# A change to a kernel

A Trainium2 kernel in raw Bass. Each change is traced through the code before it is run; then its result is given, and at the end why.

## The inputs

From the reference program:

~~~python
D_MODEL = 1024
BATCH = 1
SEQ = 256
DEPTH = 1
HEAD_DIM = 64
S5_CH = D_MODEL // 4
S5_GROUP = 16
S5_NGROUPS = S5_CH // S5_GROUP
S5_STATE = 64
S5_DT_MIN = 1e-3
S5_DT_MAX = 1e-1
MOBA_HEADS = D_MODEL // 128
MOBA_W = MOBA_HEADS * HEAD_DIM
MOBA_BLOCK = 256
MOBA_TOPK = 3
MOBA_QCHUNK = 32
ROPE_THETA = 500000.0
ROPE_DIMS = HEAD_DIM // 4
RET_HEADS = D_MODEL // 256
RET_W = RET_HEADS * HEAD_DIM
RET_CHUNK = 128
RET_ANGLE_BASE = 10000.0
MIX_W = S5_CH + MOBA_W + RET_W
SPLIT_SIZES = (S5_CH, MOBA_W, MOBA_W, MOBA_W, RET_W, RET_W, RET_W, RET_W)
IN_W = sum(SPLIT_SIZES)
SPLIT_POINTS = tuple(sum(SPLIT_SIZES[:i + 1]) for i in range(len(SPLIT_SIZES) - 1))
PEER_KEYS = 128
PEER_EXPERTS = PEER_KEYS * PEER_KEYS
PEER_HEADS = 8
PEER_TOPK = 16
PEER_QDIM = 128
PEER_CHUNK = 128
EPS = 1e-6
kernel_name = 'hymba_s5_moba_retnet_peer'
_drawn_inputs = setup_inputs
def setup_inputs(seed: int = 0) -> dict:
    key = jax.random.key(seed)
    ks = jax.random.split(key, 24)
    L, D, f32 = DEPTH, D_MODEL, jnp.float32
    nrm = lambda k, shp, sc: jax.random.normal(k, shp, f32) * sc
    gain = lambda k, n: 1.0 + 0.02 * jax.random.normal(k, (L, n), f32)
    return {
        'x': jax.random.normal(ks[0], (BATCH, SEQ, D), f32),
        'norm1_g': gain(ks[1], D),
        'w_in': nrm(ks[2], (L, D, IN_W), D ** -0.5),
        's5_lam_re': -0.5 + nrm(ks[3], (L, S5_NGROUPS, S5_STATE), 0.01),
        's5_lam_im': math.pi * jnp.arange(S5_STATE, dtype=f32) + nrm(ks[4], (L, S5_NGROUPS, S5_STATE), 0.01),
        's5_log_dt': jax.random.uniform(ks[5], (L, S5_NGROUPS), f32, math.log(S5_DT_MIN), math.log(S5_DT_MAX)),
        's5_b_re': nrm(ks[6], (L, S5_NGROUPS, S5_STATE, S5_GROUP), (2 * S5_GROUP) ** -0.5),
        's5_b_im': nrm(ks[7], (L, S5_NGROUPS, S5_STATE, S5_GROUP), (2 * S5_GROUP) ** -0.5),
        's5_c_re': nrm(ks[8], (L, S5_NGROUPS, S5_GROUP, S5_STATE), (2 * S5_STATE) ** -0.5),
        's5_c_im': nrm(ks[9], (L, S5_NGROUPS, S5_GROUP, S5_STATE), (2 * S5_STATE) ** -0.5),
        's5_d': nrm(ks[10], (L, S5_CH), 1.0),
        's5_w_glu': nrm(ks[11], (L, S5_CH, S5_CH), S5_CH ** -0.5),
        'moba_q_g': gain(ks[12], HEAD_DIM),
        'moba_k_g': gain(ks[13], HEAD_DIM),
        'mix_out_g': gain(ks[14], MIX_W),
        'w_out': nrm(ks[15], (L, MIX_W, D), 0.5 * MIX_W ** -0.5),
        'norm2_g': gain(ks[16], D),
        'peer_w_q': nrm(ks[17], (L, D, PEER_HEADS * PEER_QDIM), D ** -0.5),
        'peer_sub_keys': nrm(ks[18], (L, PEER_HEADS, 2, PEER_KEYS, PEER_QDIM // 2), (PEER_QDIM // 2) ** -0.5),
        'peer_u': nrm(ks[19], (L, PEER_EXPERTS, D), D ** -0.5),
        'peer_v': nrm(ks[20], (L, PEER_EXPERTS, D), D ** -0.5),
    }
def setup_inputs(seed=0):
    import zlib
    import numpy as np
    out = dict(_drawn_inputs(seed))
    spreads = {}
    factors = {'norm1_g': 3.977,
     's5_lam_re': 64.0,
     's5_lam_im': 28.024,
     's5_log_dt': 32.68,
     's5_b_re': 38.528,
     's5_b_im': 39.912,
     's5_c_re': 40.104,
     's5_c_im': 40.216,
     'moba_q_g': 8.0,
     'moba_k_g': 8.0,
     'mix_out_g': 6.727,
     'norm2_g': 8.0,
     'peer_w_q': 4.113,
     'peer_sub_keys': 4.102,
     'peer_u': 4.575,
     'peer_v': 4.104}
    for name, (base, spread) in spreads.items():
        noise = np.random.default_rng([zlib.crc32(name.encode()), seed]).standard_normal(out[name].shape)
        drawn = base * np.exp(spread * noise) if base else spread * noise
        out[name] = __import__('jax').numpy.asarray(drawn.astype(out[name].dtype))
    for name, factor in factors.items():
        out[name] = (out[name] * factor).astype(out[name].dtype)
    return out
~~~

## The kernel

This version passes the check below. Parts that the changes do not touch are left out, as marked.

~~~python
from contextlib import ExitStack
import numpy as np
import concourse.bass as bass
from concourse import mybir
F32 = mybir.dt.float32
F32R = mybir.dt.float32r
U32 = mybir.dt.uint32
ALU = mybir.AluOpType
ACT = mybir.ActivationFunctionType
AX = mybir.AxisListType
P = 128
S = 256
TT = S // P
D = 1024
KC = D // P
EPS = 1e-6
S5_CH, S5_GROUP, S5_STATE = 256, 16, 64
S5_NG = S5_CH // S5_GROUP
S5_T = S5_NG * S5_STATE // P
S5_C = S5_CH // P
SEG = P
SEG_LOG = 7
HD = 64
MH, MW = 8, 512
RH, RW = 4, 256
ROPE = HD // 4
SCALE = HD ** -0.5
MASKED = -1e30
NKEY = 128
EXPERTS = NKEY * NKEY
PH, PK = 8, 16
HK = PH * PK
NT = EXPERTS // P
CHUNK = 512
W_SLOTS = 3
TAIL = 4 * KC
UN = 4
TURNS = NT // UN
HALF = D // 2
GT = 4
G_TURN0 = TURNS - S // GT // UN
EXP_TURN, ROUTE_TURN = 12, 14
LOWEST = -3e38
TWO_PI = 2 * np.pi
# ... lines 45 to 49 left out
EXP_C = [1 / 40320, 1 / 5040, 1 / 720, 1 / 120, 1 / 24, 1 / 6, 0.5, 1.0]
ROUND = 1.5 * 2.0 ** 23
PI_LOW = 3.1415925
V_G1, V_G2, V_GM = 0, 8, 16
V_LR, V_LI, V_LDT = 24, 32, 40
V_D = 48
V_GQK = 50
V_N = V_GQK + 2 * HD
C_ID, C_IOTA = 0, P
C_N = 2 * P
C_RC = 0
C_RS = C_RC + TT * (ROPE // 2)
C_TC = C_RS + TT * (ROPE // 2)
C_TS = C_TC + TT * (HD // 2)
ROT_N = C_TS + TT * (HD // 2)
class Chain:
    def __init__(self, eng, sem):
        self.eng, self.sem, self.n = eng, sem, 0
    def did(self, ins):
        self.n += 1
        ins.then_inc(self.sem, 1)
    def settle(self):
        self.eng.wait_ge(self.sem, self.n)
def build(nc, x, w_in, vecs, consts, rots, decay, mask, s5_b, s5_c, w_glu, w_out, w_q, keys, u_t, v, out, spill):
    with ExitStack() as ctx:
        def sb(name, shape, dt=F32):
            return ctx.enter_context(nc.sbuf_tensor(name, shape, dt))
        def sem(name):
            return ctx.enter_context(nc.semaphore(name))
# ... lines 79 to 83 left out
        h_hi = sb("h_hi", [P, KC, S], F32R)
        h_lo = sb("h_lo", [P, KC, S], F32R)
        raw = sb("raw", [P, UN, D])
        w_hi = sb("w_hi", [P, 4, HALF], F32R)
        w_lo = sb("w_lo", [P, 4, HALF], F32R)
# ... lines 89 to 93 left out
        ps = ctx.enter_context(nc.psum_tensor("ps", [P, 8, 512], F32))
# ... lines 95 to 98 left out
        def take(n):
            a = cursor[0]
            cursor[0] += n
            assert cursor[0] <= S * NKEY, cursor[0]
            return arena[:, a:a + n]
        w_ring = [take(KC * CHUNK).rearrange("p (k n) -> p k n", k=KC) for _ in range(W_SLOTS)]
        hT = take(KC * S).rearrange("p (k t) -> p k t", k=KC)
# ... lines 106 to 139 left out
        u_tok = rawf[:, 512:1024].rearrange("p (t d) -> p t d", t=TT)
# ... lines 141 to 152 left out
        w_in_sem = [sem(f"weights_in{i}") for i in range(W_SLOTS)]
        keys_in = sem("keys_in")
        dve_steps, act_steps, pool_steps = sem("dve_steps"), sem("act_steps"), sem("pool_steps")
        sumsq_x, var_ready, std_ready, xn_ready = sem("sumsq_x"), sem("var_ready"), sem("std_ready"), sem("xn_ready")
        rx_ready = sem("rstd_x_ready")
        t_psum, hT_ready = sem("transposes_in_psum"), [sem("hT_ready_a"), sem("hT_ready_v")]
        expo_ready, mag_ready = sem("exponent_ready"), sem("mag_ready")
        ang_ready, trig_ready = sem("angles_ready"), sem("trig_ready")
        bb_ready, bT_psum, bT_ready = sem("bb_ready"), sem("bT_in_psum"), sem("bT_ready")
        u_psum, u_tok_ready, uT_psum, u_ready = sem("u_in_psum"), sem("u_tok_ready"), sem("u_t_in_psum"), sem("u_ready")
        bu_psum, bu_used, drive_ready = sem("bu_in_psum"), sem("bu_used"), sem("drive_ready")
        proj_psum, proj_ready = sem("proj_in_psum"), sem("proj_ready")
# ... lines 165 to 176 left out
        th_ready, tl_ready = sem("transposed_high_ready"), sem("transposed_low_ready")
        pq_ready, sc_psum, sc_ready = sem("pq_ready"), sem("keys_scores_in_psum"), sem("keys_scores_ready")
        raw_in = [sem(f"raw_in{i}") for i in range(UN)]
        hi_ready, lo_ready = sem("hi_ready"), sem("lo_ready")
        half_used = sem("half_used")
# ... lines 182 to 191 left out
        V = nc.vector
        A = nc.scalar
        def cols(off, n):
            return vec[:, off:off + n]
        def sm(off, n):
            return small[:, off:off + n]
        o = [0]
        def tiny(n):
            a = sm(o[0], n)
            o[0] += n
            assert o[0] <= 512, o[0]
            return a
# ... lines 204 to 214 left out
        W_N = len(w_src)
# ... lines 216 to 227 left out
        def _(sp):
# ... lines 229 to 233 left out
            for n in range(W_N):
                if n == 2:
                    sp.dma_start(rot, rots).then_inc(consts_in, 16)
                    sp.dma_start(rawf[:, 2816:3328], s5_c).then_inc(consts_in, 16)
                    sp.dma_start(glu_s, w_glu.rearrange("(c p) n -> p c n", p=P)).then_inc(consts_in, 16)
                    sp.dma_start(mask_s, mask).then_inc(consts_in, 16)
                    sp.dma_start(decay_s, decay).then_inc(consts_in, 16)
                old = n - W_SLOTS
                if old == 0:
                    sp.wait_ge(u_psum, 1)
                elif 0 < old <= 5:
                    sp.wait_ge(proj_psum, TT * old)
                elif old > 5:
                    sp.wait_ge(lo_ready, KC * (old - 5))
                width = w_src[n].shape[1]
                sp.dma_start(w_ring[n % W_SLOTS][:, :, 0:width],
                             w_src[n].rearrange("(k p) n -> p k n", p=P)).then_inc(w_in_sem[n % W_SLOTS], 16)
            def load_tile(weights, tile, s):
                sp.dma_start(raw[:, s, :], weights[tile]).then_inc(raw_in[s], 16)
            sp.wait_ge(mix_ready, 1)
            for s in range(UN):
                load_tile(u_t, s, s)
            sp.wait_ge(lo_ready, 2 * KC)
            sp.dma_start(keys_s, keys).then_inc(keys_in, 16)
            def keys_turn(t, weights, nxt, store):
                for s in range(UN):
                    sp.wait_ge(lo_ready, TAIL + 8 * t + 2 * s + 2)
                    load_tile(weights, nxt + s, s)
                    if store and s % 2:
                        sp.wait_ge(act_ready, UN * t + s + 1)
                        sp.dma_start(spill[2 * t + s // 2], acts[:, s - 1:s + 1, :].rearrange("p a t -> p (a t)"))\
                            .then_inc(spilled[s // 2], 16)
# ... lines 266 to 285 left out
        def _(pe):
            def chunk_in(n):
                pe.wait_ge(w_in_sem[n % W_SLOTS], 16 * (n // W_SLOTS + 1))
                return w_ring[n % W_SLOTS]
            def transpose_rows(src, loaded=None):
                for t in range(TT):
                    if loaded:
                        pe.wait_ge(loaded[t], 16)
                    for k in range(KC):
                        mm = pe.transpose(ps[:, k // 2, (k % 2) * S + t * P:(k % 2) * S + (t + 1) * P],
                                          src[:, t, k * P:(k + 1) * P], ident)
                        if t == TT - 1 and k % 2:
                            mm.then_inc(t_psum, 1)
            def keep_warm(operand, bank, n):
                for _ in range(n):
                    pe.matmul(ps[:, bank, 0:P], operand, operand, start=True, stop=True)
            def project(n, t):
                w = chunk_in(n)
                if n >= 3:
                    pe.wait_ge(proj_ready, 2 * (n - 3) + t + 1)
                for k in range(KC):
                    mm = pe.matmul(ps[:, 2 * ((n - 1) % 2) + t, :], hT[:, k, t * P:(t + 1) * P], w[:, k, :],
                                   start=(k == 0), stop=(k == KC - 1))
                mm.then_inc(proj_psum, 1)
            def drive(c):
                for r in range(2):
                    for j in range(4):
                        mm = pe.matmul(ps[:, 4 + j, r * S:(r + 1) * S],
                                       bT[32 * j:32 * j + 32, r * 2 + c, :], uT[32 * j:32 * j + 32, c, :],
                                       start=True, stop=True)
                mm.then_inc(bu_psum, 1)
            pe.wait_ge(zeros_ready, 1)
            keep_warm(mv[:, 0, 0:P], 7, 9)
            pe.wait_ge(con_in, 16)
            transpose_rows(xs, x_in)
            w = chunk_in(0)
            for t in range(TT):
                for k in range(KC):
                    if t == 0:
                        pe.wait_ge(hT_ready[k // 4], k % 4 + 1)
                    mm = pe.matmul(ps[:, 4, t * S5_CH:(t + 1) * S5_CH], hT[:, k, t * P:(t + 1) * P], w[:, k, 0:S5_CH],
                                   start=(k == 0), stop=(k == KC - 1))
            mm.then_inc(u_psum, 1)
            project(1, 0)
            pe.wait_ge(u_tok_ready, TT)
            for c in range(S5_C):
                for t in range(TT):
# ... lines 333 to 337 left out
                    mm = pe.transpose(ps[:, 6, (r * 2 + c) * P:(r * 2 + c + 1) * P],
                                      bb[:, r, 4 * c:4 * c + 4, :].rearrange("p j c -> p (j c)"), ident)
            mm.then_inc(bT_psum, 1)
            project(1, 1)
            pe.wait_ge(u_ready, 1)
            pe.wait_ge(bT_ready, 1)
            drive(0)
            project(2, 0)
            pe.wait_ge(bu_used, 1)
            drive(1)
            project(2, 1)
            project(3, 0)
            project(3, 1)
            pe.wait_ge(bu_used, 2)
            pe.wait_ge(rot_ready, 2)
            for a in range(2):
# ... lines 354 to 390 left out
            def turn(bank, blocks):
                for h, src in enumerate(blocks):
                    mm = pe.transpose(ps[:, bank, h * P:(h + 1) * P], src, ident)
                mm.then_inc(pT_psum, 1)
# ... lines 395 to 448 left out
                pe.matmul(ps[:, 5, c], att1[:, g, 0:P], mv[:, 0, c], start=True, stop=False)
                mm = pe.matmul(ps[:, 5, c], att1[:, g, P:S], mv[:, 1, c], start=False, stop=True)
            mm.then_inc(o_psum, 1)
            def halves_product(dst, pairs, first, last):
                for i, (s_hi, s_lo, m_hi, m_lo) in enumerate(pairs):
                    end = last and i == len(pairs) - 1
                    pe.matmul(dst, s_hi, m_hi, start=first and i == 0, stop=False)
                    pe.matmul(dst, s_hi, m_lo, start=False, stop=False)
                    mm = pe.matmul(dst, s_lo, m_hi, start=False, stop=end)
                return mm
            keep_warm(ident, 7, 16)
            pe.wait_ge(mix_ready, 1)
            transpose_rows(ymix)
            for n in range(2):
                for k in range(KC):
                    if n == 0:
                        pe.wait_ge(th_ready, k + 1)
                        pe.wait_ge(tl_ready, k + 1)
                    pe.wait_ge(lo_ready, KC * n + k + 1)
                    for t in range(TT):
                        r = slice(t * P, (t + 1) * P)
                        mm = halves_product(ps[:, 4 + 2 * n + t, :],
# ... lines 471 to 476 left out
            for n in range(2):
                for k in range(KC):
                    if n == 0:
                        pe.wait_ge(th_ready, KC + k + 1)
                        pe.wait_ge(tl_ready, KC + k + 1)
                    pe.wait_ge(lo_ready, KC * (2 + n) + k + 1)
                    for h in range(4):
                        c = slice(h * P, (h + 1) * P)
                        mm = halves_product(ps[:, 4 * (1 - n) + h, 0:S],
# ... lines 486 to 488 left out
            def key_scores(t):
                for h in range(PH):
                    for c in range(2):
                        r = slice(HD * c, HD * (c + 1))
                        mm = pe.matmul(ps[:, 4 + 2 * c + h // 4, (h % 4) * NKEY:(h % 4 + 1) * NKEY],
                                       pqT[r, h, t * P:(t + 1) * P], keys_s[r, h, :], start=True, stop=True)
                mm.then_inc(sc_psum, 1)
            def keys_turn(t, groups=None, first=False, first_group=False):
                for s in range(UN):
                    if not (first and s < 2):
                        pe.wait_ge(act_ready, UN * t + s - 1)
                    for h in range(2):
                        pe.wait_ge(lo_ready, TAIL + 8 * t + 2 * s + h + 1)
                        slot = 2 * (s % 2) + h
                        pairs = [(w_hi[:, slot, k * P:(k + 1) * P], w_lo[:, slot, k * P:(k + 1) * P],
                                  h_hi[:, 4 * h + k, :], h_lo[:, 4 * h + k, :]) for k in range(4)]
                        halves_product(ps[:, s % 2, 0:S], pairs, h == 0, h == 1).then_inc(half_used, 1)
                    if groups is not None:
                        g = groups + s
                        pe.wait_ge(hot_ready, g + 1)
                        if not (first_group and s < 2):
                            pe.wait_ge(group_done, g - 1)
                        for q in range(GT):
                            mm = pe.matmul(ps[:, 4 + 2 * (s % 2) + q // 2, (q % 2) * 2 * NKEY:(q % 2 + 1) * 2 * NKEY],
                                           hot_j[:, s % 2, q, :], hot_gate[:, s % 2, q].rearrange("p a i -> p (a i)"),
                                           start=True, stop=True)
                        mm.then_inc(group_psum, 1)
# ... lines 516 to 553 left out
        def rotation(src, heads, m, cos, sin, scratch):
            views = []
            for t in range(TT):
                x_ = src[:, t, 0:heads * HD].rearrange("p (h d) -> p h d", d=HD)
                size = heads * m
                ta, tb = (scratch[:, (2 * t + i) * size:(2 * t + i + 1) * size].rearrange("p (h d) -> p h d", h=heads)
                          for i in range(2))
                co, si = (rot[:, o_ + t * m:o_ + (t + 1) * m].unsqueeze(1).to_broadcast([P, heads, m]) for o_ in (cos, sin))
                views.append((x_[:, :, 0:m], x_[:, :, m:2 * m], co, si, ta, tb))
            return views
        @block.vector
        def _(dve):
# ... lines 566 to 568 left out
            def step(ins):
                did(ins)
                settle()
            def tt(out_, a, b, op):
                return V.tensor_tensor(out_, a, b, op)
            def rstd_from(sums_, n, width, dst=rstd):
                V.tensor_scalar(std[:, 0:n], sums_, 1.0 / width, EPS, ALU.mult, ALU.add).then_inc(var_ready, 1)
                n_var[0] += 1
                dve.wait_ge(std_ready, n_var[0])
                return V.reciprocal(dst[:, 0:n], std[:, 0:n])
# ... lines 579 to 588 left out
                step(V.scalar_tensor_tensor(dt, dt, c_, rest, ALU.add, ALU.mult))
            step(V.scalar_tensor_tensor(dt, dt, 1.0, power, ALU.add, ALU.mult))
            tt(expo, cols(V_LR, 8), dt, ALU.mult).then_inc(expo_ready, 1)
            for k in range(4, KC):
                dve.wait_ge(t_psum, k // 2 + 1)
                V.tensor_scalar(hT[:, k, :], ps[:, k // 2, (k % 2) * S:(k % 2 + 1) * S], cols(V_G1 + k, 1), None,
                                ALU.mult).then_inc(hT_ready[1], 1)
            dve.wait_ge(sumsq_x, TT)
            rstd_from(ss_x, TT, D, rx).then_inc(rx_ready, 1)
            lr, li = cols(V_LR, 8), cols(V_LI, 8)
# ... lines 599 to 666 left out
            def head_rms(a):
                dve.wait_ge(qk_sq, a + 1)
                d_ = slice(16 * a, 16 * a + 16)
                step(V.tensor_reduce(sums[:, d_].rearrange("p (t h) -> p t h", t=TT),
                                     mv.rearrange("p t (h d) -> p t h d", d=HD), AX.X, ALU.add))
                rstd_from(sums[:, d_], 16, HD, qk_rstd[:, d_]).then_inc(qk_rstd_ready, 1)
# ... lines 673 to 689 left out
            def scans(g, init):
                for j in range(S5_T):
                    for z, z0 in ((zr, z0r), (zi, z0i)):
                        zs = z[:, j, g * SEG:(g + 1) * SEG]
                        did(V.tensor_tensor_scan(zs, mag[:, j:j + 1].to_broadcast([P, SEG]), zs,
                                                 z0[:, j:j + 1] if init else 0.0, ALU.mult, ALU.add))
                settle()
# ... lines 697 to 708 left out
            def rotate_back(c):
                js = slice(4 * c, 4 * c + 4)
                did(tt(seg(xr[:, js]), seg(zr[:, js]), phase(pc, js), ALU.mult))
                did(tt(seg(tmp1), seg(zi[:, js]), phase(pS, js), ALU.mult))
                settle()
                did(tt(xr[:, js], xr[:, js], tmp1, ALU.subtract))
                did(tt(seg(zr[:, js]), seg(zr[:, js]), phase(pS, js), ALU.mult))
                did(tt(seg(zi[:, js]), seg(zi[:, js]), phase(pc, js), ALU.mult))
                settle()
                did(tt(zi[:, js], zi[:, js], zr[:, js], ALU.add))
                settle()
# ... lines 720 to 799 left out
                    ins.then_inc(mix_ready, 1)
                else:
                    did(ins)
            def transposed_low(gain, n):
                for k in range(KC):
                    dve.wait_ge(th_ready, n * KC + 2 * (k // 2) + 2)
                    V.scalar_tensor_tensor(h_lo[:, k, :], ps[:, k // 2, (k % 2) * S:(k % 2 + 1) * S], cols(gain + k, 1),
                                           h_hi[:, k, :].bitcast(F32), ALU.mult, ALU.subtract).then_inc(tl_ready, 1)
            transposed_low(V_GM, 0)
            for n in range(2):
                dve.wait_ge(half_used, KC * (n + 1))
                for t in range(TT):
                    c = slice(CHUNK * n, CHUNK * (n + 1))
                    tt(xs[:, t, c], xs[:, t, c], ps[:, 4 + 2 * n + t, :], ALU.add).then_inc(sum2_ready, 1)
            dve.wait_ge(sumsq_2, 4)
            step(tt(ss_x, ss_2[:, 0:2], ss_2[:, 2:4], ALU.add))
            step(rstd_from(ss_x, TT, D))
            V.tensor_scalar(xn[:, 0, :], xs[:, 0, :], rstd[:, 0:1], None, ALU.mult).then_inc(xn_ready, 1)
            transposed_low(V_G2, 1)
            def best(dst, where, src, scratch):
                for d_, s_ in zip(dst, src):
                    did(V.max(d_[:, 0:8], s_))
                settle()
                for d_, w_, s_, x_ in zip(dst, where, src, scratch):
                    did(V.max_index(w_[:, 0:8], d_[:, 0:8], s_))
                    did(V.match_replace(x_, d_[:, 0:8], s_, LOWEST))
                settle()
                for d_, x_ in zip(dst, scratch):
                    did(V.max(d_[:, 8:16], x_))
                settle()
                for d_, w_, x_ in zip(dst, where, scratch):
                    did(V.max_index(w_[:, 8:16], d_[:, 8:16], x_))
                settle()
# ... lines 833 to 870 left out
            def group_out(g, b):
                dve.wait_ge(group_high, g + 1)
                parts = ps[:, 4 + 2 * b:6 + 2 * b, :].rearrange("p b (t a i) -> p (b t) a i", t=2, a=2)
                tt(routing[:, bass.ds(g * GT, GT), :], routing[:, bass.ds(g * GT, GT), :], parts[:, :, 1, :],
                   ALU.add).then_inc(group_done, 1)
# ... lines 876 to 921 left out
        def _(act):
# ... lines 923 to 925 left out
            def root(n):
                n_std[0] += 1
                act.wait_ge(var_ready, n_std[0])
                A.activation(std[:, 0:n], std[:, 0:n], ACT.Sqrt).then_inc(std_ready, 1)
            def slice_high(n, k):
                m = KC * n + k
                if k == 0:
                    act.wait_ge(w_in_sem[(6 + n) % W_SLOTS], 16 * ((6 + n) // W_SLOTS + 1))
                if m >= 4:
                    act.wait_ge(half_used, m - 3)
                A.activation(w_hi[:, m % 4, :], w_ring[(6 + n) % W_SLOTS][:, k, :], ACT.Copy).then_inc(hi_ready, 1)
            def transposed_high(gain, n):
                for k in range(KC):
                    act.wait_ge(t_psum, 4 * (n + 1) + k // 2 + 1)
                    A.activation(h_hi[:, k, :], ps[:, k // 2, (k % 2) * S:(k % 2 + 1) * S], ACT.Copy,
                                 scale=cols(gain + k, 1)).then_inc(th_ready, 1)
            for t in range(TT):
                act.wait_ge(x_in[t], 16)
                if t:
                    act.wait_ge(sumsq_x, t)
                A.activation(xn[:, t, :], xs[:, t, :], ACT.Square, accum_out=ss_x[:, t:t + 1]).then_inc(sumsq_x, 1)
            act.wait_ge(params_in, 32)
            for k in range(4):
                act.wait_ge(t_psum, k // 2 + 1)
                A.activation(hT[:, k, :], ps[:, k // 2, (k % 2) * S:(k % 2 + 1) * S], ACT.Copy,
                             scale=cols(V_G1 + k, 1)).then_inc(hT_ready[0], 1)
            root(TT)
            act.wait_ge(expo_ready, 1)
            A.activation(mag, expo, ACT.Exp).then_inc(mag_ready, 1)
            act.wait_ge(ang_ready, 1)
            did(A.activation(s1, ang, ACT.Sin))
            settle()
            A.activation(c1, half, ACT.Sin).then_inc(trig_ready, 1)
            act.wait_ge(rx_ready, 1)
            act.wait_ge(u_psum, 1)
            for t in range(TT):
                A.activation(u_tok[:, t, :], ps[:, 4, t * S5_CH:(t + 1) * S5_CH], ACT.Copy,
                             scale=rx[:, t:t + 1]).then_inc(u_tok_ready, 1)
            act.wait_ge(uT_psum, 1)
            A.activation(uT, ps[:, 5, :].rearrange("p (c t) -> p c t", c=S5_C), ACT.Copy).then_inc(u_ready, 1)
            act.wait_ge(bT_psum, 1)
            A.activation(bT, ps[:, 6, :].rearrange("p (a s) -> p a s", a=4), ACT.Copy).then_inc(bT_ready, 1)
            dst = [qk[:, :, 0:MW], qk[:, :, MW:2 * MW], ret[:, :, 0:2 * RW], ret[:, :, 2 * RW:4 * RW], mv]
            def projected(n, t):
                act.wait_ge(proj_psum, 2 * n + t + 1)
                A.activation(dst[n][:, t, :], ps[:, 2 * (n % 2) + t, :], ACT.Copy,
                             scale=rx[:, t:t + 1]).then_inc(proj_ready, 1)
            def exps(places):
                for a, g in places:
                    A.activation(a, a, ACT.Exp, bias=hmax[:, g:g + 1], accum_out=hsum[:, g:g + 1]).then_inc(exp_ready, 1)
            for n in range(2):
                for t in range(TT):
                    projected(n, t)
                act.wait_ge(proj_ready, 2 * n + 2)
                if n:
                    act.wait_ge(qk_rstd_ready, 1)
                A.activation(mv, dst[n], ACT.Square).then_inc(qk_sq, 1)
                root(16)
            projected(2, 0)
            projected(2, 1)
            act.wait_ge(rotT_psum, 1)
# ... lines 987 to 1000 left out
            def probs_back(n, bank, d_):
                act.wait_ge(pT_psum, n + 1)
                A.activation(d_, ps[:, bank, :].rearrange("p (h k) -> p h k", h=4), ACT.Copy).then_inc(pT_ready, 1)
# ... lines 1004 to 1018 left out
                act.wait_ge(o_psum, t + 1)
                A.activation(squares[:, 1024 + MW * t:1024 + MW * (t + 1)], ps[:, 4 + t, :], ACT.Square).then_inc(o_sq, 1)
                root(8)
            for k in range(4):
                slice_high(0, k)
            transposed_high(V_GM, 0)
            for n in range(2):
                for k in range(KC):
                    if n or k >= 4:
                        slice_high(n, k)
            for n in range(2):
                for t in range(TT):
                    c = slice(CHUNK * n, CHUNK * (n + 1))
                    act.wait_ge(sum2_ready, TT * n + t + 1)
                    A.activation(done_proj[:, CHUNK * t:CHUNK * (t + 1)] if n == 0 else
                                 done_proj[:, 1024 + CHUNK * t:1024 + CHUNK * (t + 1)], xs[:, t, c], ACT.Square,
                                 accum_out=ss_2[:, 2 * n + t:2 * n + t + 1]).then_inc(sumsq_2, 1)
            for k in range(4):
                slice_high(2, k)
            root(TT)
            act.wait_ge(xn_ready, 1)
            A.activation(xn[:, 1, :], xs[:, 1, :], ACT.Copy, scale=rstd[:, 1:2]).then_inc(xn_ready, 1)
            transposed_high(V_G2, 1)
            for k in range(4, KC):
                slice_high(2, k)
            def queries(n):
                act.wait_ge(half_used, KC * (3 + n))
                for h in range(4):
                    A.activation(pqT[:, 4 * n + h, :], ps[:, 4 * (1 - n) + h, 0:S], ACT.Copy).then_inc(pq_ready, 1)
            for k in range(4):
                slice_high(3, k)
            queries(0)
            for k in range(4, KC):
                slice_high(3, k)
            def key_scores(t):
                act.wait_ge(sc_psum, t + 1)
                for b in range(4):
                    A.activation(sc[:, t, b // 2, 4 * (b % 2):4 * (b % 2) + 4, :],
                                 ps[:, 4 + b, :].rearrange("p (h n) -> p h n", h=4), ACT.Copy).then_inc(sc_ready, 1)
            def high(n, s, turn):
                act.wait_ge(raw_in[s], 16 * turn + 16)
                for h in range(2):
                    act.wait_ge(half_used, TAIL + 2 * n + h - 3)
                    A.activation(w_hi[:, 2 * (s % 2) + h, :], raw[:, s, h * HALF:(h + 1) * HALF], ACT.Copy)\
                        .then_inc(hi_ready, 1)
            def keys_turn(t, groups=None, first=False, first_group=False):
                for s in range(UN):
                    n = UN * t + s
                    high(n + 1, (s + 1) % UN, t + (s + 1) // UN)
                    if groups is not None and not (first_group and s == 0):
                        group_out(groups + s - 1, (s - 1) % 2)
                    if s % 2 == 0 and not first:
                        act.wait_ge(spilled[s // 2], 16 * t)
                    act.wait_ge(half_used, TAIL + 2 * n + 2)
                    A.activation(acts[:, s, :], ps[:, s % 2, 0:S], ACT.Gelu_apprx_tanh).then_inc(act_ready, 1)
            def group_out(g, b):
                act.wait_ge(group_psum, g + 1)
                parts = ps[:, 4 + 2 * b:6 + 2 * b, :].rearrange("p b (t a i) -> p (b t) a i", t=2, a=2)
                A.activation(routing[:, bass.ds(g * GT, GT), :], parts[:, :, 0, :], ACT.Copy).then_inc(group_high, 1)
# ... lines 1078 to 1109 left out
        def _(pool):
            G = nc.gpsimd
            ch = Chain(pool, pool_steps)
            did, settle = ch.did, ch.settle
            def rotate(views, ready):
                for x1, x2, co, si, ta, tb in views:
                    did(G.tensor_tensor(ta, x2, si, ALU.mult))
                    did(G.tensor_tensor(tb, x1, si, ALU.mult))
                settle()
                for x1, x2, co, si, ta, tb in views:
                    did(G.tensor_tensor(x1, x1, co, ALU.mult))
                    did(G.tensor_tensor(x2, x2, co, ALU.mult))
                settle()
                for n, (x1, x2, co, si, ta, tb) in enumerate(views):
                    did(G.tensor_tensor(x1, x1, ta, ALU.subtract))
                    ins = G.tensor_tensor(x2, x2, tb, ALU.add)
                    if n == TT - 1:
                        ins.then_inc(ready, 1)
                    else:
                        did(ins)
                settle()
            for a in range(2):
                heads = qk[:, :, a * MW:(a + 1) * MW]
                h4 = heads.rearrange("p t (h d) -> p t h d", d=HD)
                pool.wait_ge(qk_rstd_ready, a + 1)
                for t in range(TT):
                    r_v = qk_rstd[:, 16 * a + 8 * t:16 * a + 8 * t + 8].unsqueeze(2).to_broadcast([P, MH, HD])
# ... lines 1137 to 1143 left out
                rotate(rotation(heads, MH, ROPE // 2, C_RC, C_RS, rot_tmp[:, 1024:2048]), rot_ready)
            pool.wait_ge(proj_ready, 6)
            rotate(rotation(ret, 2 * RH, HD // 2, C_TC, C_TS, rot_tmp), ret_rot_ready)
            for m in range(TAIL):
                n, k = m // KC, m % KC
                pool.wait_ge(hi_ready, m + 1)
                G.tensor_tensor(w_lo[:, m % 4, :], w_ring[(6 + n) % W_SLOTS][:, k, :], w_hi[:, m % 4, :].bitcast(F32),
                                ALU.subtract).then_inc(lo_ready, 1)
            def low(t):
                for s in range(UN):
                    for h in range(2):
                        pool.wait_ge(hi_ready, TAIL + 8 * t + 2 * s + h + 1)
                        slot = 2 * (s % 2) + h
                        G.tensor_tensor(w_lo[:, slot, :], raw[:, s, h * HALF:(h + 1) * HALF],
                                        w_hi[:, slot, :].bitcast(F32), ALU.subtract).then_inc(lo_ready, 1)
# ... lines 1159 to 1202 left out
_OUT = (S, D)
def kernel(**inputs):
# ... lines 1205 to 1208 left out
    for name, a in layout(inputs).items():
        a = np.ascontiguousarray(a)
        arrays[f"in_{name}"] = a
        args[name] = nc.dram_tensor(f"in_{name}", a.shape, mybir.dt.from_np(a.dtype), kind="ExternalInput").ap()
    args["out"] = nc.dram_tensor("out_0", _OUT, F32, kind="ExternalOutput").ap()
    args["spill"] = nc.dram_tensor("act_spill", (NT // 2, P, 2 * S), F32, kind="Internal").ap()
# ... lines 1215 to 1218 left out
~~~

## The check

Each version is built for the chip and then run in the instruction-level simulator with its race detector on. The run must end, and the outputs must be finite and agree with the reference within bounds. A version can fail by a data race, a semaphore race, a deadlock, NaN or inf, wrong values, a read of memory that it has not written, or a refusal by the build. The simulator fills memory that was never written with NaN and refuses most reads of bytes that still belong to an earlier tile. The race detector takes semaphore waits and drains, with what follows from them, as order. Queue order serves between TensorE's matmuls and transposes, except in the row-tile case below; on another engine it does not order a compute instruction's write after an earlier compute instruction's read, whatever the distance. It also counts as data races, when nothing orders them, two engines on one PSUM bank and 32-partition quadrant, reads included; two matmuls from different row tiles of one tiling mode into one bank and quadrant; and two Pool instructions in which different Q7 cores both read or both write the same 16 partitions, the cores being counted from each operand's start partition. A wait on an engine's compute instruction covers its earlier compute instructions. Most reads of SBUF or PSUM bytes last written under another tensor's name are refused, padding included.

## Change 1, to the kernel above

~~~diff
--- before.py
+++ after.py
@@ -33,7 +33,8 @@
 NT = EXPERTS // P
 CHUNK = 512
 W_SLOTS = 3
-TAIL = 4 * KC
+FRONT = 4 * KC
+TAIL = FRONT + 4 * KC
 UN = 4
 TURNS = NT // UN
 HALF = D // 2
@@ -62,6 +63,9 @@
 C_TC = C_RS + TT * (ROPE // 2)
 C_TS = C_TC + TT * (HD // 2)
 ROT_N = C_TS + TT * (HD // 2)
+def slice_place(m):
+    chunk = m // KC if m < FRONT else 6 + (m - FRONT) // KC
+    return chunk, m % KC, S5_CH if chunk == 0 else CHUNK
 class Chain:
     def __init__(self, eng, sem):
         self.eng, self.sem, self.n = eng, sem, 0
@@ -155,7 +159,7 @@
         dve_steps, act_steps, pool_steps = sem("dve_steps"), sem("act_steps"), sem("pool_steps")
         sumsq_x, var_ready, std_ready, xn_ready = sem("sumsq_x"), sem("var_ready"), sem("std_ready"), sem("xn_ready")
         rx_ready = sem("rstd_x_ready")
-        t_psum, hT_ready = sem("transposes_in_psum"), [sem("hT_ready_a"), sem("hT_ready_v")]
+        t_psum, hT_ready = sem("transposes_in_psum"), sem("hT_ready")
         expo_ready, mag_ready = sem("exponent_ready"), sem("mag_ready")
         ang_ready, trig_ready = sem("angles_ready"), sem("trig_ready")
         bb_ready, bT_psum, bT_ready = sem("bb_ready"), sem("bT_in_psum"), sem("bT_ready")
@@ -239,12 +243,12 @@
                     sp.dma_start(mask_s, mask).then_inc(consts_in, 16)
                     sp.dma_start(decay_s, decay).then_inc(consts_in, 16)
                 old = n - W_SLOTS
-                if old == 0:
-                    sp.wait_ge(u_psum, 1)
-                elif 0 < old <= 5:
-                    sp.wait_ge(proj_psum, TT * old)
-                elif old > 5:
-                    sp.wait_ge(lo_ready, KC * (old - 5))
+                if 0 <= old < 4:
+                    sp.wait_ge(lo_ready, KC * (old + 1))
+                elif 4 <= old < 6:
+                    sp.wait_ge(proj_psum, TT * (old - 3))
+                elif old >= 6:
+                    sp.wait_ge(lo_ready, FRONT + KC * (old - 5))
                 width = w_src[n].shape[1]
                 sp.dma_start(w_ring[n % W_SLOTS][:, :, 0:width],
                              w_src[n].rearrange("(k p) n -> p k n", p=P)).then_inc(w_in_sem[n % W_SLOTS], 16)
@@ -253,7 +257,7 @@
             sp.wait_ge(mix_ready, 1)
             for s in range(UN):
                 load_tile(u_t, s, s)
-            sp.wait_ge(lo_ready, 2 * KC)
+            sp.wait_ge(lo_ready, FRONT + 2 * KC)
             sp.dma_start(keys_s, keys).then_inc(keys_in, 16)
             def keys_turn(t, weights, nxt, store):
                 for s in range(UN):
@@ -301,8 +305,8 @@
                     pe.matmul(ps[:, bank, 0:P], operand, operand, start=True, stop=True)
             def project(n, t):
                 w = chunk_in(n)
-                if n >= 3:
-                    pe.wait_ge(proj_ready, 2 * (n - 3) + t + 1)
+                pe.wait_ge(proj_ready, 2 * (n - 3) + t + 1)
+                pe.wait_ge(hT_ready, 2)
                 for k in range(KC):
                     mm = pe.matmul(ps[:, 2 * ((n - 1) % 2) + t, :], hT[:, k, t * P:(t + 1) * P], w[:, k, :],
                                    start=(k == 0), stop=(k == KC - 1))
@@ -314,19 +318,36 @@
                                        bT[32 * j:32 * j + 32, r * 2 + c, :], uT[32 * j:32 * j + 32, c, :],
                                        start=True, stop=True)
                 mm.then_inc(bu_psum, 1)
+            def halves_product(dst, pairs, first, last):
+                for i, (s_hi, s_lo, m_hi, m_lo) in enumerate(pairs):
+                    end = last and i == len(pairs) - 1
+                    pe.matmul(dst, s_hi, m_hi, start=first and i == 0, stop=False)
+                    pe.matmul(dst, s_hi, m_lo, start=False, stop=False)
+                    mm = pe.matmul(dst, s_lo, m_hi, start=False, stop=end)
+                return mm
             pe.wait_ge(zeros_ready, 1)
             keep_warm(mv[:, 0, 0:P], 7, 9)
             pe.wait_ge(con_in, 16)
             transpose_rows(xs, x_in)
-            w = chunk_in(0)
-            for t in range(TT):
-                for k in range(KC):
-                    if t == 0:
-                        pe.wait_ge(hT_ready[k // 4], k % 4 + 1)
-                    mm = pe.matmul(ps[:, 4, t * S5_CH:(t + 1) * S5_CH], hT[:, k, t * P:(t + 1) * P], w[:, k, 0:S5_CH],
-                                   start=(k == 0), stop=(k == KC - 1))
-            mm.then_inc(u_psum, 1)
-            project(1, 0)
+            def by_slices(n, ks, dst, last=None):
+                for k in ks:
+                    m = KC * n + k
+                    if n == 0:
+                        pe.wait_ge(th_ready, k + 1)
+                        pe.wait_ge(tl_ready, k + 1)
+                    pe.wait_ge(lo_ready, m + 1)
+                    width = slice_place(m)[2]
+                    for t in range(TT):
+                        r = slice(t * P, (t + 1) * P)
+                        mm = halves_product(dst(t), [(h_hi[:, k, r], h_lo[:, k, r], w_hi[:, m % 4, 0:width],
+                                                      w_lo[:, m % 4, 0:width])], k == 0, k == KC - 1)
+                    mm.then_inc(half_used, 1)
+            by_slices(0, range(KC), lambda t: ps[:, 4 + 3 * t, 0:S5_CH])
+            def part(n, a):
+                if n >= 3 and a == 0:
+                    pe.wait_ge(proj_ready, 2 * (n - 2))
+                by_slices(n, range(4 * a, 4 * a + 4), lambda t: ps[:, 2 * ((n - 1) % 2) + t, :])
+            part(1, 0)
             pe.wait_ge(u_tok_ready, TT)
             for c in range(S5_C):
                 for t in range(TT):
@@ -338,16 +359,16 @@
                     mm = pe.transpose(ps[:, 6, (r * 2 + c) * P:(r * 2 + c + 1) * P],
                                       bb[:, r, 4 * c:4 * c + 4, :].rearrange("p j c -> p (j c)"), ident)
             mm.then_inc(bT_psum, 1)
-            project(1, 1)
+            part(1, 1)
             pe.wait_ge(u_ready, 1)
             pe.wait_ge(bT_ready, 1)
             drive(0)
-            project(2, 0)
+            part(2, 0)
             pe.wait_ge(bu_used, 1)
             drive(1)
-            project(2, 1)
-            project(3, 0)
-            project(3, 1)
+            part(2, 1)
+            part(3, 0)
+            part(3, 1)
             pe.wait_ge(bu_used, 2)
             pe.wait_ge(rot_ready, 2)
             for a in range(2):
@@ -449,22 +470,15 @@
                 pe.matmul(ps[:, 5, c], att1[:, g, 0:P], mv[:, 0, c], start=True, stop=False)
                 mm = pe.matmul(ps[:, 5, c], att1[:, g, P:S], mv[:, 1, c], start=False, stop=True)
             mm.then_inc(o_psum, 1)
-            def halves_product(dst, pairs, first, last):
-                for i, (s_hi, s_lo, m_hi, m_lo) in enumerate(pairs):
-                    end = last and i == len(pairs) - 1
-                    pe.matmul(dst, s_hi, m_hi, start=first and i == 0, stop=False)
-                    pe.matmul(dst, s_hi, m_lo, start=False, stop=False)
-                    mm = pe.matmul(dst, s_lo, m_hi, start=False, stop=end)
-                return mm
             keep_warm(ident, 7, 16)
             pe.wait_ge(mix_ready, 1)
             transpose_rows(ymix)
             for n in range(2):
                 for k in range(KC):
                     if n == 0:
-                        pe.wait_ge(th_ready, k + 1)
-                        pe.wait_ge(tl_ready, k + 1)
-                    pe.wait_ge(lo_ready, KC * n + k + 1)
+                        pe.wait_ge(th_ready, KC + k + 1)
+                        pe.wait_ge(tl_ready, KC + k + 1)
+                    pe.wait_ge(lo_ready, FRONT + KC * n + k + 1)
                     for t in range(TT):
                         r = slice(t * P, (t + 1) * P)
                         mm = halves_product(ps[:, 4 + 2 * n + t, :],
@@ -477,9 +491,9 @@
             for n in range(2):
                 for k in range(KC):
                     if n == 0:
-                        pe.wait_ge(th_ready, KC + k + 1)
-                        pe.wait_ge(tl_ready, KC + k + 1)
-                    pe.wait_ge(lo_ready, KC * (2 + n) + k + 1)
+                        pe.wait_ge(th_ready, 2 * KC + k + 1)
+                        pe.wait_ge(tl_ready, 2 * KC + k + 1)
+                    pe.wait_ge(lo_ready, FRONT + KC * (2 + n) + k + 1)
                     for h in range(4):
                         c = slice(h * P, (h + 1) * P)
                         mm = halves_product(ps[:, 4 * (1 - n) + h, 0:S],
@@ -589,10 +603,12 @@
                 step(V.scalar_tensor_tensor(dt, dt, c_, rest, ALU.add, ALU.mult))
             step(V.scalar_tensor_tensor(dt, dt, 1.0, power, ALU.add, ALU.mult))
             tt(expo, cols(V_LR, 8), dt, ALU.mult).then_inc(expo_ready, 1)
-            for k in range(4, KC):
-                dve.wait_ge(t_psum, k // 2 + 1)
-                V.tensor_scalar(hT[:, k, :], ps[:, k // 2, (k % 2) * S:(k % 2 + 1) * S], cols(V_G1 + k, 1), None,
-                                ALU.mult).then_inc(hT_ready[1], 1)
+            def transposed_low(gain, n):
+                for k in range(KC):
+                    dve.wait_ge(th_ready, n * KC + 2 * (k // 2) + 2)
+                    V.scalar_tensor_tensor(h_lo[:, k, :], ps[:, k // 2, (k % 2) * S:(k % 2 + 1) * S], cols(gain + k, 1),
+                                           h_hi[:, k, :].bitcast(F32), ALU.mult, ALU.subtract).then_inc(tl_ready, 1)
+            transposed_low(V_G1, 0)
             dve.wait_ge(sumsq_x, TT)
             rstd_from(ss_x, TT, D, rx).then_inc(rx_ready, 1)
             lr, li = cols(V_LR, 8), cols(V_LI, 8)
@@ -800,14 +816,9 @@
                     ins.then_inc(mix_ready, 1)
                 else:
                     did(ins)
-            def transposed_low(gain, n):
-                for k in range(KC):
-                    dve.wait_ge(th_ready, n * KC + 2 * (k // 2) + 2)
-                    V.scalar_tensor_tensor(h_lo[:, k, :], ps[:, k // 2, (k % 2) * S:(k % 2 + 1) * S], cols(gain + k, 1),
-                                           h_hi[:, k, :].bitcast(F32), ALU.mult, ALU.subtract).then_inc(tl_ready, 1)
-            transposed_low(V_GM, 0)
+            transposed_low(V_GM, 1)
             for n in range(2):
-                dve.wait_ge(half_used, KC * (n + 1))
+                dve.wait_ge(half_used, FRONT + KC * (n + 1))
                 for t in range(TT):
                     c = slice(CHUNK * n, CHUNK * (n + 1))
                     tt(xs[:, t, c], xs[:, t, c], ps[:, 4 + 2 * n + t, :], ALU.add).then_inc(sum2_ready, 1)
@@ -815,7 +826,7 @@
             step(tt(ss_x, ss_2[:, 0:2], ss_2[:, 2:4], ALU.add))
             step(rstd_from(ss_x, TT, D))
             V.tensor_scalar(xn[:, 0, :], xs[:, 0, :], rstd[:, 0:1], None, ALU.mult).then_inc(xn_ready, 1)
-            transposed_low(V_G2, 1)
+            transposed_low(V_G2, 2)
             def best(dst, where, src, scratch):
                 for d_, s_ in zip(dst, src):
                     did(V.max(d_[:, 0:8], s_))
@@ -927,16 +938,18 @@
                 n_std[0] += 1
                 act.wait_ge(var_ready, n_std[0])
                 A.activation(std[:, 0:n], std[:, 0:n], ACT.Sqrt).then_inc(std_ready, 1)
-            def slice_high(n, k):
-                m = KC * n + k
-                if k == 0:
-                    act.wait_ge(w_in_sem[(6 + n) % W_SLOTS], 16 * ((6 + n) // W_SLOTS + 1))
-                if m >= 4:
-                    act.wait_ge(half_used, m - 3)
-                A.activation(w_hi[:, m % 4, :], w_ring[(6 + n) % W_SLOTS][:, k, :], ACT.Copy).then_inc(hi_ready, 1)
+            def slices_high(ms):
+                for m in ms:
+                    n, k, width = slice_place(m)
+                    if k == 0:
+                        act.wait_ge(w_in_sem[n % W_SLOTS], 16 * (n // W_SLOTS + 1))
+                    if m >= 4:
+                        act.wait_ge(half_used, m - 3)
+                    A.activation(w_hi[:, m % 4, 0:width], w_ring[n % W_SLOTS][:, k, 0:width], ACT.Copy)\
+                        .then_inc(hi_ready, 1)
             def transposed_high(gain, n):
                 for k in range(KC):
-                    act.wait_ge(t_psum, 4 * (n + 1) + k // 2 + 1)
+                    act.wait_ge(t_psum, 4 * n + k // 2 + 1)
                     A.activation(h_hi[:, k, :], ps[:, k // 2, (k % 2) * S:(k % 2 + 1) * S], ACT.Copy,
                                  scale=cols(gain + k, 1)).then_inc(th_ready, 1)
             for t in range(TT):
@@ -945,42 +958,55 @@
                     act.wait_ge(sumsq_x, t)
                 A.activation(xn[:, t, :], xs[:, t, :], ACT.Square, accum_out=ss_x[:, t:t + 1]).then_inc(sumsq_x, 1)
             act.wait_ge(params_in, 32)
-            for k in range(4):
-                act.wait_ge(t_psum, k // 2 + 1)
-                A.activation(hT[:, k, :], ps[:, k // 2, (k % 2) * S:(k % 2 + 1) * S], ACT.Copy,
-                             scale=cols(V_G1 + k, 1)).then_inc(hT_ready[0], 1)
+            transposed_high(V_G1, 0)
+            slices_high(range(0, 4))
             root(TT)
             act.wait_ge(expo_ready, 1)
             A.activation(mag, expo, ACT.Exp).then_inc(mag_ready, 1)
+            slices_high(range(4, 8))
             act.wait_ge(ang_ready, 1)
             did(A.activation(s1, ang, ACT.Sin))
             settle()
             A.activation(c1, half, ACT.Sin).then_inc(trig_ready, 1)
+            slices_high(range(8, 12))
             act.wait_ge(rx_ready, 1)
-            act.wait_ge(u_psum, 1)
-            for t in range(TT):
-                A.activation(u_tok[:, t, :], ps[:, 4, t * S5_CH:(t + 1) * S5_CH], ACT.Copy,
+            act.wait_ge(half_used, KC)
+            for t in range(TT):
+                A.activation(u_tok[:, t, :], ps[:, 4 + 3 * t, 0:S5_CH], ACT.Copy,
                              scale=rx[:, t:t + 1]).then_inc(u_tok_ready, 1)
+            slices_high(range(12, 16))
             act.wait_ge(uT_psum, 1)
             A.activation(uT, ps[:, 5, :].rearrange("p (c t) -> p c t", c=S5_C), ACT.Copy).then_inc(u_ready, 1)
             act.wait_ge(bT_psum, 1)
             A.activation(bT, ps[:, 6, :].rearrange("p (a s) -> p a s", a=4), ACT.Copy).then_inc(bT_ready, 1)
+            slices_high(range(16, 20))
             dst = [qk[:, :, 0:MW], qk[:, :, MW:2 * MW], ret[:, :, 0:2 * RW], ret[:, :, 2 * RW:4 * RW], mv]
             def projected(n, t):
-                act.wait_ge(proj_psum, 2 * n + t + 1)
+                if n < 3:
+                    act.wait_ge(half_used, KC * (n + 2))
+                else:
+                    act.wait_ge(proj_psum, 2 * (n - 3) + t + 1)
                 A.activation(dst[n][:, t, :], ps[:, 2 * (n % 2) + t, :], ACT.Copy,
                              scale=rx[:, t:t + 1]).then_inc(proj_ready, 1)
             def exps(places):
                 for a, g in places:
                     A.activation(a, a, ACT.Exp, bias=hmax[:, g:g + 1], accum_out=hsum[:, g:g + 1]).then_inc(exp_ready, 1)
-            for n in range(2):
-                for t in range(TT):
-                    projected(n, t)
+            def square_heads(n):
                 act.wait_ge(proj_ready, 2 * n + 2)
                 if n:
                     act.wait_ge(qk_rstd_ready, 1)
                 A.activation(mv, dst[n], ACT.Square).then_inc(qk_sq, 1)
-                root(16)
+            projected(0, 0)
+            projected(0, 1)
+            square_heads(0)
+            slices_high(range(20, 24))
+            root(16)
+            slices_high(range(24, 28))
+            projected(1, 0)
+            projected(1, 1)
+            square_heads(1)
+            slices_high(range(28, 32))
+            root(16)
             projected(2, 0)
             projected(2, 1)
             act.wait_ge(rotT_psum, 1)
@@ -1019,13 +1045,9 @@
                 act.wait_ge(o_psum, t + 1)
                 A.activation(squares[:, 1024 + MW * t:1024 + MW * (t + 1)], ps[:, 4 + t, :], ACT.Square).then_inc(o_sq, 1)
                 root(8)
-            for k in range(4):
-                slice_high(0, k)
-            transposed_high(V_GM, 0)
-            for n in range(2):
-                for k in range(KC):
-                    if n or k >= 4:
-                        slice_high(n, k)
+            slices_high(range(FRONT, FRONT + 4))
+            transposed_high(V_GM, 1)
+            slices_high(range(FRONT + 4, FRONT + 2 * KC))
             for n in range(2):
                 for t in range(TT):
                     c = slice(CHUNK * n, CHUNK * (n + 1))
@@ -1033,23 +1055,19 @@
                     A.activation(done_proj[:, CHUNK * t:CHUNK * (t + 1)] if n == 0 else
                                  done_proj[:, 1024 + CHUNK * t:1024 + CHUNK * (t + 1)], xs[:, t, c], ACT.Square,
                                  accum_out=ss_2[:, 2 * n + t:2 * n + t + 1]).then_inc(sumsq_2, 1)
-            for k in range(4):
-                slice_high(2, k)
+            slices_high(range(FRONT + 2 * KC, FRONT + 2 * KC + 4))
             root(TT)
             act.wait_ge(xn_ready, 1)
             A.activation(xn[:, 1, :], xs[:, 1, :], ACT.Copy, scale=rstd[:, 1:2]).then_inc(xn_ready, 1)
-            transposed_high(V_G2, 1)
-            for k in range(4, KC):
-                slice_high(2, k)
+            transposed_high(V_G2, 2)
+            slices_high(range(FRONT + 2 * KC + 4, FRONT + 3 * KC))
             def queries(n):
-                act.wait_ge(half_used, KC * (3 + n))
+                act.wait_ge(half_used, FRONT + KC * (3 + n))
                 for h in range(4):
                     A.activation(pqT[:, 4 * n + h, :], ps[:, 4 * (1 - n) + h, 0:S], ACT.Copy).then_inc(pq_ready, 1)
-            for k in range(4):
-                slice_high(3, k)
+            slices_high(range(FRONT + 3 * KC, FRONT + 3 * KC + 4))
             queries(0)
-            for k in range(4, KC):
-                slice_high(3, k)
+            slices_high(range(FRONT + 3 * KC + 4, TAIL))
             def key_scores(t):
                 act.wait_ge(sc_psum, t + 1)
                 for b in range(4):
@@ -1128,6 +1146,18 @@
                     else:
                         did(ins)
                 settle()
+            def slices_low(ms):
+                for m in ms:
+                    n, k, width = slice_place(m)
+                    pool.wait_ge(hi_ready, m + 1)
+                    G.tensor_tensor(w_lo[:, m % 4, 0:width], w_ring[n % W_SLOTS][:, k, 0:width],
+                                    w_hi[:, m % 4, 0:width].bitcast(F32), ALU.subtract).then_inc(lo_ready, 1)
+            slices_low(range(0, 16))
+            pool.wait_ge(tl_ready, KC)
+            for c in range(2):
+                d_ = slice(4 * c, 4 * c + 4)
+                G.tensor_tensor(hT[:, d_], h_hi[:, d_].bitcast(F32), h_lo[:, d_].bitcast(F32), ALU.add).then_inc(hT_ready, 1)
+            slices_low(range(16, FRONT))
             for a in range(2):
                 heads = qk[:, :, a * MW:(a + 1) * MW]
                 h4 = heads.rearrange("p t (h d) -> p t h d", d=HD)
@@ -1144,11 +1174,7 @@
                 rotate(rotation(heads, MH, ROPE // 2, C_RC, C_RS, rot_tmp[:, 1024:2048]), rot_ready)
             pool.wait_ge(proj_ready, 6)
             rotate(rotation(ret, 2 * RH, HD // 2, C_TC, C_TS, rot_tmp), ret_rot_ready)
-            for m in range(TAIL):
-                n, k = m // KC, m % KC
-                pool.wait_ge(hi_ready, m + 1)
-                G.tensor_tensor(w_lo[:, m % 4, :], w_ring[(6 + n) % W_SLOTS][:, k, :], w_hi[:, m % 4, :].bitcast(F32),
-                                ALU.subtract).then_inc(lo_ready, 1)
+            slices_low(range(FRONT, TAIL))
             def low(t):
                 for s in range(UN):
                     for h in range(2):
~~~

### Trace

1. The diff, hunk by hunk.
 - `FRONT` = 32 and `TAIL` = 64; `slice_place(m)` maps slices to chunks 0..3 (m < 32), then 6..9.
 - `hT_ready` becomes one semaphore.
 - SP: reload waits for the `w_ring` slots, and the `keys_s` wait.
 - PE: `project` gains an `hT_ready` wait, `halves_product` moves up, `by_slices`/`part` replace chunks 0..3 (banks 4, 7, then 0..3), and later `th_ready`, `tl_ready` and `lo_ready` targets shift.
 - DVE: `transposed_low` moves up and gains a first use; `half_used` targets shift.
 - ACT: `slices_high`, `transposed_high` renumbered, `projected` waits changed, front order interleaved, tail calls rewritten.
 - Pool: `slices_low`, and `hT` built from `h_hi` + `h_lo`.

2. Slice map. m=0..7 gives chunk 0, width 256; m=8 gives (1,0,512); m=31 gives (3,7,512); m=32 gives (6,0,512); m=63 gives (9,7,512). The 256 columns of chunk 0 are those loaded, and PE reads `w_hi[:, m % 4, 0:width]` at the same width. No unwritten column is read.

3. Do the ring reloads come after the last reader? n=3 (slot 0) waits `lo_ready` 8, which ends chunk 0; n=4 waits 16; n=5 waits 24; n=6 waits 32, the end of chunk 3 in slot 0. Each Pool subtraction waits `hi_ready`, so `lo_ready` covers ACT's read too. n=7 waits `proj_psum` 2, n=8 waits 4, and only `project(4)` and `project(5)` now increment it. n=9 waits 40, the end of chunk 6. `w_in_sem[0]` steps 16, 32, 48, each step issued only after ACT used the previous one. Slots 1 and 2 go from ACT's wait at 16 to PE's at 32, with the next loads behind `proj_psum`. No early count is possible.

4. Can `w_hi`/`w_lo` slots be overwritten early? For m=4 ACT waits `half_used` 1; for m=19, 16; for m=35, 32. PE reaches that increment after `lo_ready` m-3, so Pool's read of the old slot is also behind it. Pool's write of m follows `hi_ready` m+1 and therefore PE's old reads. The slots are closed.

5. Do the first transposes still hold banks 0..3 when `part(1, 0)` writes banks 0 and 1? `by_slices(0, ...)` waits `th_ready` and `tl_ready` from 1 to 8, so ACT and DVE have both finished all four banks. DVE waits `2 * (k // 2) + 2`, which is past ACT's two reads of that bank, and `t_psum` places both after PE's writes there. No collision.

6. Banks 4 and 7. Chunk 0 writes `ps[:, 4 + 3 * t, 0:S5_CH]`: t=0 bank 4, t=1 bank 7. The two interleaved accumulation groups thus avoid one shared bank; the Trainium skill's PSUM page says a second `first_mm` in one bank and quadrant clears the first group's bits. `start` is true only at k=0 in its first product. ACT reads after `half_used` 8, and PE waits `u_tok_ready` 2 before `drive(0)` reuses banks 4..7. `part` likewise gives each t its own bank.

7. Deadlock in the front? The schedule by slices:
 - ACT gives hi 4 after `transposed_high`; DVE's low halves need only `th_ready`. PE and Pool reach 4. `root(TT)` needs DVE's variance, which follows `transposed_low`.
 - hi 5..8 need `half_used` 1..4; hi 9..12 need 5..8. `u_tok` needs 8; all available.
 - hi 13..16 need 9..12, from `part(1, 0)`. PE then waits `u_tok_ready`, already issued.
 - PE's transposes precede `part(1, 1)`; ACT's `uT_psum` and `bT_psum` waits follow hi 16. Then hi 17..20 need 13..16 from `part(1, 1)`. Closed.
 - `projected(0, ...)` needs `half_used` 16. hi 21..24 need 17..20 from `part(2, 0)`, which precedes the `bu_used` 1 wait.

8. Middle of the front: does `root(16)` block what DVE needs? `drive(1)` depends on `part(2, 0)` and `bu_used` 1, neither needing slices after that root. After it, hi 25..28 need 21..24 from `part(2, 1)`, whose hi 24 was issued before the root. hi 29..32 need 25..28 from `part(3, 0)`; that waits `proj_ready` 2, issued by then, and `lo_ready` 28. `square_heads(1)` needs `qk_rstd_ready` 1 from `head_rms(0)`. `part(3, 1)` then runs to 32 before PE waits `bu_used` 2 and `rot_ready` 2. DVE's exact order between these calls is left out; no printed wait closes a cycle.

9. Does Pool hold the chain? `slices_low(range(0, 16))`, `tl_ready` 8, two adds, then slices to 32 all precede the rotations. hi 32 does not need a rotation, so Pool arrives at `qk_rstd_ready`. `projected(2, ...)` needs `half_used` 32, available.

10. `hT`. Each half writes 4 planes, and together they cover k=0..7. Inputs and output are SBUF, float32 views, from partition 0, so each Q7 core stays on its own partitions. Both increments belong to Pool; `project` waits 2. Only chunks 4 and 5 use `project`, whose calls are in left-out lines, as are all other `hT` aliases. `proj_ready` for `project(4, 0)` is 3, the reader of bank 2: `projected(1, 0)`. `projected(3, 0)` waits `proj_psum` 1 and `projected(4, 1)` waits 4.

11. Could the second `transposed_high` overwrite `h_hi` under PE or Pool? `slices_high(range(FRONT, FRONT + 4))` waits up to `half_used` 32, so PE's front reads are done. Pool's adds precede `lo_ready` 17, on which PE's slice 16 waited, so Pool's reads are covered. DVE's `h_lo` writes wait for the new `th_ready`.

12. Tail arithmetic. `t_psum` targets are 4n + 1..4 with n=1, 2, the old 4(n+1) values. `th_ready` starts at 9 and 17. `half_used` waits are 40 and 48 on DVE, 56 and 64 in `queries`. The expert loop uses `TAIL` 64 and all three counters end there. Removed waits: `u_psum` has lost its printed incrementer together with both printed waiters.

13. Values and operands. `halves_product` with these F32R tensors already served the output projection; it drops only low times low. The DVE form takes one PSUM input. `mv` is overwritten by ACT after `half_used`, hence after `keep_warm`. Is `h_hi`, `h_lo`, `w_hi` or `w_lo` borrowed by front-phase scratch? No printed view does so; the alias lines are left out.

14. Weighing: no printed line gives a failure. The riskiest access is the early reuse of `w_hi`/`w_lo`, closed by `act.wait_ge(half_used, m - 3)` behind PE's `lo_ready` wait; the interleaved front is the next risk and its counts advance. The forecast is a pass, with residual doubt from unseen aliases and DVE order.

Verdict before the run: it passes the check (chance of passing: 77 in 100).

### Result

The version passed the check.

## Why change 1 passed

A near version deadlocked:

~~~text
DeadlockException: Deadlock detected!
simulate(): machine quiescent with 65 timeline(s) still parked — deadlock:
  core 0 I-2443: parked on SemWait { wait: SyncWait { sync_type: semaphore, id: 115, ant_name: Some("std_ready"), wait_mode: sem_ge_imm, wait_value: Some(2), wait_reg: None }, receive_overhead_ns: 7 }
  core 0 I-3508: parked on SemWait { wait: SyncWait { sync_type: semaphore, id: 180, ant_name: Some("half_used"), wait_mode: sem_ge_imm, wait_value: Some(21), wait_reg: None }, receive_overhead_ns: 8 }
[cut]
~~~

From that version to this one:

~~~diff
--- before.py
+++ after.py
@@ -1001,6 +1001,6 @@
             square_heads(0)
             slices_high(range(20, 24))
+            root(16)
             slices_high(range(24, 28))
-            root(16)
             projected(1, 0)
             projected(1, 1)
~~~

The version holds because `root(16)` stands before `slices_high(range(24, 28))`. For m=24, `act.wait_ge(half_used, m - 3)` asks for 21. Slice 20 makes that increment, the first in `part(2, 1)`, and PE reaches `part(2, 1)` only after `pe.wait_ge(bu_used, 1)` and `drive(1)`.

Slices 20 to 23 need only `half_used` 17 to 20 from `part(2, 0)`, which precedes the `bu_used` wait. ACT therefore reaches the root without DVE having released the banks.

The near version put slices 24 to 27 first. Its message shows both ends: I-3508 parked on `half_used` 21, the wait of m=24, and I-2443 parked on `std_ready` 2. `root(TT)` supplies the first `std_ready` and the first `root(16)` the second, which `head_rms(0)` awaits through `dve.wait_ge(std_ready, n_var[0])`.

The middle link is likely PE at `bu_used` 1, with DVE releasing it only after `head_rms(0)`: the message is cut and those DVE lines are left out.

The rule comes from the code's waits and the message: a queue stopped at one wait cannot issue the increment behind it. Nothing here was run on a chip.

The trace in hindsight. The forecast was right. The last point of step 7 decided it: slices 20 to 23 need only `part(2, 0)`, "which precedes the `bu_used` 1 wait". Step 8 left open that `bu_used` may itself depend on that root, resting on "DVE's exact order between these calls is left out"; the near version's run points to that dependence.

Step 3 is short by one count: "`w_in_sem[0]` steps 16, 32, 48". Chunks 0, 3, 6 and 9 share slot 0, so the steps are 16, 32, 48 and 64, and ACT waits for 64 on chunk 9. Its conclusion stands, since chunk 9 loads only after `lo_ready` 40.

Step 14 ranked slot reuse above the interleaved front, where the near version broke. The pass settles, for the simulator, the doubts about left-out aliases in steps 10 and 13 and about DVE order in step 8.

To carry over. When slice work throttled by a consumer's counter is interleaved into an engine's queue, check for each batch that the increments it awaits do not depend, through the other engines, on an instruction queued behind that batch, as `root(16)` was here.
